# A change to a kernel

A Trainium2 kernel in raw Bass. Each change is traced through the code before it is run; then its result is given, and at the end why.

## The inputs

From the reference program:

~~~python
D_MODEL = 1024
BATCH = 1
SEQ = 512
DEPTH = 2
D_MIX = D_MODEL
CHUNK = 128
A_GROUPS = 4
A_WIDTH = D_MIX // 4
A_HEAD = A_WIDTH // A_GROUPS
B_GROUPS = 4
B_WIDTH = D_MIX // 4
CONV_W = 3
C_HEADS = 4
C_WIDTH = D_MIX // 2
C_HEAD = C_WIDTH // C_HEADS
ROPE_BASE = 10000.0
D_PROJ = 2 * A_WIDTH + 3 * B_WIDTH + 4 * C_WIDTH
D_FF = 2816
MACARON = 0.5
EPS = 1e-6
N_EVEN = (DEPTH + 1) // 2
N_ODD = DEPTH // 2
POOL_DIM = D_MODEL // 2
POOL_WINDOWS = (2, 4, 8, 16)
N_POOL_GROUPS = len(POOL_WINDOWS)
POOL_GROUP_DIM = POOL_DIM // N_POOL_GROUPS
MLA_HEADS = 8
QK_NOPE_DIM = 64
QK_ROPE_DIM = 32
QK_DIM = QK_NOPE_DIM + QK_ROPE_DIM
V_HEAD_DIM = 64
Q_LORA_RANK = 256
KV_LORA_RANK = 128
Q_BLOCK = 128
EVEN_IN_DIM = POOL_DIM + Q_LORA_RANK + KV_LORA_RANK + QK_ROPE_DIM
EVEN_MIX_DIM = POOL_DIM + MLA_HEADS * V_HEAD_DIM
LRU_WIDTH = D_MODEL
LRU_HEADS = 4
LRU_HEAD_DIM = LRU_WIDTH // LRU_HEADS
CONV_WIDTH = 4
LRU_C = 8.0
MEM_TOKENS = 256
MEM_HEADS = 4
RMS_EPS = 1e-6
def setup_inputs(seed=0):
    out = dict(first_inputs(seed))
    for name, value in second_inputs(seed + 1).items():
        if name != "x":
            out[name + "_2"] = value
    return out
def setup_inputs(seed=0):
    import zlib
    import numpy as np
    out = dict(_drawn_inputs(seed))
    spreads = {}
    factors = {'ev_norm_2': 4.138,
     'ev_pool_scale_2': 4.693,
     'ev_q_norm_2': 8.0,
     'ev_kv_norm_2': 8.0,
     'od_norm_2': 4.72,
     'od_b_rgate_2': 8.0,
     'od_b_igate_2': 8.0,
     'xa_norm_x_2': 8.0,
     'xa_norm_mem_2': 8.0,
     'ffn_norm_2': 3.138,
     'final_norm_2': 2.792}
    for name, (base, spread) in spreads.items():
        noise = np.random.default_rng([zlib.crc32(name.encode()), seed]).standard_normal(out[name].shape)
        drawn = base * np.exp(spread * noise) if base else spread * noise
        out[name] = __import__('jax').numpy.asarray(drawn.astype(out[name].dtype))
    for name, factor in factors.items():
        out[name] = (out[name] * factor).astype(out[name].dtype)
    return out
~~~

## The kernel

This version passes the check below. Parts that the changes do not touch are left out, as marked.

~~~python
from contextlib import ExitStack
import numpy as np
import concourse.bass as bass
from concourse import mybir
F32 = mybir.dt.float32
F32R = mybir.dt.float32r
I32 = mybir.dt.int32
ALU = mybir.AluOpType
ACT = mybir.ActivationFunctionType
AX = mybir.AxisListType
P = 128
SEQ = 512
D = 1024
KD = D // P
NB = SEQ // P
# ... lines 16 to 22 left out
MEM = 256
# ... lines 24 to 27 left out
MLA_HEADS = 8
# ... lines 29 to 31 left out
XH = 4
# ... lines 33 to 39 left out
M2_STAGE = 6
# ... lines 41 to 45 left out
    at = 0
# ... lines 47 to 52 left out
    at = 0
# ... lines 54 to 92 left out
U = unit_order()
# ... lines 94 to 102 left out
    "m2_tensor": "fsum kvsum qsum kv_up q_up pool_up",
# ... lines 104 to 122 left out
    def tick(self, name, *event, by=1):
        of = SEMAPHORE.get(name, name)
        self.counts[of] = self.counts.get(of, 0) + by
        self.values[(name, *event)] = self.counts[of]
        return self.handle(of), by
    def at(self, name, *event):
        return self.handle(SEMAPHORE.get(name, name)), self.known[(name, *event)] if self.known else 1
class Memory:
    def __init__(self, nc, ctx):
# ... lines 132 to 140 left out
        self.sq, self.xs, self.sd = sb("sq", SEQ), sb("xs", SEQ), sb("sd", SEQ)
        self.ones, self.ident = sb("ones", P, side="right"), sb("ident", P, side="right")
        self.epsilons, self.later = sb("epsilons", P, side="right"), sb("later", P, side="right")
# ... lines 144 to 146 left out
        self.bank = [ctx.enter_context(nc.psum_tensor(f"bank{n}", [P, 512], F32)) for n in range(8)]
# ... lines 148 to 150 left out
        self.m2 = self.mixer2_tiles()
        self.xa = [self.memory_tiles(a) for a in range(2)]
        self.m3 = self.mixer3_tiles()
    def sb(self, name, cols, dt=F32, side="left"):
# ... lines 155 to 157 left out
        for name, cols, dt in table:
# ... lines 159 to 170 left out
    def mixer1_tiles(self, l):
        return self.scoped(f"m1{l}", [
            ("yh", KD * SEQ, F32R), ("yl", KD * SEQ, F32R), ("ct", SEQ, F32), ("sn", SEQ, F32),
            ("dk", C_HEADS * SEQ, F32), ("ws", 4 * P, F32), ("bs", 2 * P, F32), ("kr", SEQ, F32), ("qr", SEQ, F32),
# ... lines 175 to 178 left out
    def mixer2_tiles(self):
        outer = self.stack
        with ExitStack() as st:
            self.stack = st
            out = self.scoped("m2", [("yh", KD * SEQ, F32R), ("yl", KD * SEQ, F32R)])
            out |= self.group("m2", [
                ("below_ub2", 6 * SEQ, F32), ("ub2", 2 * SEQ, F32), ("below_rot", 6 * SEQ, F32), ("rot", 2 * SEQ, F32),
                ("Q", MLA_HEADS * SEQ, F32), ("K", MLA_HEADS * SEQ, F32),
                ("V", NB * SEQ, F32)])
            out |= self.scoped("m2", [("ch2", SEQ, F32R), ("cl2", SEQ, F32R)])
            out |= self.group("m2", [
                ("pr0", 10 * P, F32), ("pr1", 10 * P, F32), ("pt", 10 * P, F32), ("ub0", SEQ + 16, F32), ("ub1", SEQ + 16, F32),
# ... lines 191 to 196 left out
    def memory_tiles(self, a):
        return self.scoped(f"xa{a}", [
# ... lines 199 to 202 left out
            ("mx0", NB, F32), ("mx1", NB, F32), ("sums0", NB, F32), ("sums1", NB, F32), ("pt", 2 * SEQ, F32),
# ... lines 204 to 216 left out
def seq(t, k, n=SEQ):
    return t[:, k * n:(k + 1) * n]
# ... lines 219 to 227 left out
            return lambda m: M.lc(l, "next", m)
    name, at = {6: ("xax", 0), 7: ("ffn", 0), 8: ("od", 0), 9: ("xax", 8), 10: ("ffn", 8), 11: ("final2", 0)}[i]
    return lambda m: M.rc(name, at + m)
LENS = [SEQ - P * i for i in range(NB)]
OFFS = [sum(LENS[:i]) for i in range(NB)]
# ... lines 233 to 239 stand in the diff
def score_part(bank, i, a=0, b=None):
    at = SCORE_AT[i][1]
    return bank[SCORE_AT[i][0]][:, at + a:at + (WIDE[i] if b is None else b)]
def tensor_program(pe, S, M):
    bank = M.bank
# ... lines 245 to 254 left out
    def part(key, out, pairs, which, first, last, arrive=None):
        u = U[key]
# ... lines 257 to 268 left out
    def unit(key, out, pairs, first=True, last=True, arrive=None):
        u = U[key]
        hi, lo = M.whi[u % SLOTS], M.wlo[u % SLOTS]
        pe.wait_ge(*S.at("hi", u))
        for k, (h, l) in enumerate(pairs):
# ... lines 274 to 278 left out
        for k, (h, l) in enumerate(pairs):
# ... lines 280 to 282 left out
    def high(key, out, arrive=None):
        hi = M.whi[U[key] % SLOTS]
        pe.wait_ge(*S.at("hi", U[key]))
# ... lines 286 to 290 left out
    def low(key, out):
        lo = M.wlo[U[key] % SLOTS]
        pe.wait_ge(*S.at("lo", U[key]))
        for k in range(KD):
            mm = pe.matmul(out, seq(lo, k, P), gx[k][0], start=False, stop=k == KD - 1)
        mm.then_inc(*S.tick("used", U[key]))
    def project(key, out, i=None):
        unit(key, out, gx, arrive=[("gx", i - 1, k) for k in range(KD)] if i is not None else None)
    def product3(out, u, cols, h, l, first, last):
        hi, lo = M.whi[u % SLOTS], M.wlo[u % SLOTS]
        pe.matmul(out, hi[:, cols], h, start=first, stop=False)
        pe.matmul(out, hi[:, cols], l, start=False, stop=False)
        return pe.matmul(out, lo[:, cols], h, start=False, stop=last)
# ... lines 304 to 333 left out
        i, T = F_STAGE[f], M.f[f]
# ... lines 335 to 344 left out
        i, T = M1_STAGE[l], M.m1[l]
# ... lines 346 to 414 left out
    def mixer2():
        T = M.m2
# ... lines 417 to 420 left out
        sums = claim(6, "Rn_root")
# ... lines 422 to 435 left out
        for pair in range(MLA_HEADS // 2):
# ... lines 437 to 449 left out
        for half in range(2):
# ... lines 451 to 539 left out
        for which in ((6, 3), (7,)):
# ... lines 541 to 546 left out
        i, T = XA_STAGE[a], M.xa[a]
# ... lines 548 to 642 left out
        T = M.m3
# ... lines 644 to 679 left out
def scalar_program(act, S, M, T_in):
    bank = M.bank
# ... lines 682 to 689 left out
    def ahead(key):
        split_hi(U[key] + AHEAD)
# ... lines 692 to 695 left out
    def residual(i, keys):
        per, gain = len(keys) // KD, gain_after(M, i)
        if i == M2_STAGE - 1:
            act.wait_ge(*S.at("hidden", 3, KF - 1))
            act.dma_start(M.m2["rsin"][:, :].bitcast(I32), T_in["pos"]).then_inc(*S.tick("pos2", by=16))
        for m in range(KD):
# ... lines 702 to 704 left out
            if i == M2_STAGE - 1 and m == 2:
                for name in ("rsin", "rcos"):
                    act.wait_ge(*S.at("angle", name))
                    act.activation(M.m2[name][:, :], M.m2[name][:, :], ACT.Sin).then_inc(*S.tick("sin", name))
# ... lines 709 to 711 left out
            if i < F_STAGE[5]:
                act.activation(seq(M.gxh, m), seq(M.x, m), ACT.Copy, scale=gain(m)).then_inc(*S.tick("gxh", i, m))
            if i == M2_STAGE - 1:
                act.wait_ge(*S.at("acc2", m - 1))
                act.activation(M.sd[:, :], seq(M.x, m), ACT.Square, scale=M.rc("final1", m)).then_inc(*S.tick("sq2", m))
    def fresh():
        act.wait_ge(*S.at("rcol"))
        for m in range(KD):
            act.wait_ge(*S.at(f"x_tile{m}"))
            act.activation(seq(M.gxh, m), seq(M.x, m), ACT.Copy, scale=M.rc("first", m)).then_inc(
# ... lines 722 to 730 left out
        i, T = F_STAGE[f], M.f[f]
# ... lines 732 to 741 left out
    def mixer1(l):
        i, T = M1_STAGE[l], M.m1[l]
        act.wait_ge(*S.at("gx", i - 1, KD - 1))
        for t, src in ((T["ct"], T_in["cos"]), (T["sn"], T_in["sin"]), (T["dk"], T_in["decay"]),
                       (T["ws"], T_in["ws"][l]), (T["bs"], T_in["bs"][l])):
            act.dma_start(t[:, :], src).then_inc(*S.tick("tables", l, by=16))
# ... lines 748 to 758 left out
        for n in range(2):
            act.wait_ge(*S.at("var", l, n))
            act.activation((T["kr"], T["qr"])[n][:, :], bank[4 + n][:, :], ACT.Sqrt, bias=EPS, scale=1.0 / 64).then_inc(
                *S.tick("vroot", l, n))
        def head_root(h):
# ... lines 764 to 766 left out
            act.activation(T["inv"][:, :], bank[4][:, :], ACT.Sqrt, bias=EPS, scale=1.0 / P).then_inc(
                *S.tick("hroot", l, h))
        for h in range(C_HEADS):
            ahead(("m1", l, 4 + 4 * h))
            if h:
                head_root(h - 1)
            ahead(("m1", l, 5 + 4 * h))
            ahead(("m1", l, 6 + 4 * h))
# ... lines 775 to 777 left out
            act.activation(T["vtok"][:, :], bank[4][:, :], ACT.Copy).then_inc(*S.tick("vtok", l, h))
            ahead(("m1", l, 7 + 4 * h))
# ... lines 780 to 788 left out
        for j in range(2):
            act.wait_ge(*S.at("gturn", l, j))
            act.activation(seq(T["vtg"], j), bank[6 + j][:, :], ACT.Copy).then_inc(*S.tick("vtg", l, j))
        for n in range(20, 26):
            ahead(("m1", l, n))
        residual(i, [("o1", l, m) for m in range(KD)])
    def mixer2():
        T = M.m2
        act.wait_ge(*S.at("gx", M2_STAGE - 1, KD - 1))
        act.dma_start(T["inv"][:, :], T_in["invcnt"]).then_inc(*S.tick("inv2", by=16))
        ahead(("m2", 0))
        act.wait_ge(*S.at("fsum"))
        act.wait_ge(*S.at("acc", M2_STAGE - 1, KD - 1))
        act.activation(M.sq[:, :], bank[6][:, :], ACT.Sqrt, bias=EPS * EPS, scale=1.0 / D).then_inc(*S.tick("Rn_root"))
        root(M2_STAGE)
        ahead(("m2", 2))
        act.wait_ge(*S.at("c", 2))
        act.activation(T["ub0"][:, 0:SEQ], seq(T["Q"], 6), ACT.Square).then_inc(*S.tick("csq2", 2))
        ahead(("m2", 3))
        for j in range(2):
            act.wait_ge(*S.at("c", j))
            act.activation(T[f"ub{1 + j}"][:, 0:SEQ], seq(T["Q"], 4 + j), ACT.Square).then_inc(*S.tick("csq2", j))
        act.wait_ge(*S.at("kvsum"))
        act.activation(seq(T["Q"], 0), bank[7][:, :], ACT.Sqrt, bias=EPS, scale=1.0 / P).then_inc(*S.tick("kvroot"))
        ahead(("m2", 1))
        act.wait_ge(*S.at("cn", 2))
        act.activation(T["ch2"][:, :], seq(T["Q"], 6), ACT.Copy).then_inc(*S.tick("ch", 2))
        act.wait_ge(*S.at("qsum"))
        act.activation(seq(T["Q"], 1), bank[7][:, :], ACT.Sqrt, bias=EPS, scale=0.5 / P).then_inc(*S.tick("qroot"))
        ahead(("m2", 4))
        for j in range(2):
            act.wait_ge(*S.at("cn", j))
            act.activation(T[f"ch{j}"], seq(T["Q"], 4 + j), ACT.Copy).then_inc(*S.tick("ch", j))
        ahead(("kvup",))
        for pair in range(MLA_HEADS // 2):
            act.wait_ge(*S.at("kv_up", pair))
            act.activation(T["K"][0:64, 2 * pair * SEQ:(2 * pair + 1) * SEQ], bank[h_bank(pair)][0:64, :],
                           ACT.Copy).then_inc(*S.tick("knope", pair))
# ... lines 827 to 835 stand in the diff
            act.activation(seq(T["yh"], j), M.sd[:, :], ACT.Copy).then_inc(*S.tick("pooled_hi", j))
        def pool_hi(j):
# ... lines 838 to 854 stand in the diff
                    act.wait_ge(*S.at("q_up", half, 2) if e == 0 else S.at("used", U[("qup", half)]))
# ... lines 856 to 908 stand in the diff
            keep_values(h)
        load_memory(0)
        residual(M2_STAGE, [("o2", m) if m > 1 else None for m in range(KD)])
    def load_memory(a):
        act.dma_start(M.xa[a]["mem"][:, :].rearrange("p (k t) -> p k t", k=KD),
                      T_in["memT"].rearrange("(k p) t -> p k t", p=P)).then_inc(*S.tick("mem", a, by=16))
    def memory(a):
        i, T = XA_STAGE[a], M.xa[a]
        scale = (D // XH) ** -0.5
        def both(kind, h):
            for j in range(2):
                ahead((kind, a, h, j))
        def keep_values(h):
# ... lines 922 to 924 left out
            act.activation(T[f"Vh{h % 2}"][:, :], bank[6][:, :], ACT.Copy).then_inc(*S.tick("Vh", a, h))
        def exponentials(h):
            n = h % 2
            if h > 1:
                act.wait_ge(*S.at("turn3", a, h - 2, 1))
            for s in range(2):
                act.wait_ge(*S.at("mx3", a, h, s))
                for e in range(2):
                    m = 2 * s + e
                    act.activation(seq(T[f"pr{n}"], m, MEM), seq(bank[4 + s], e, MEM), ACT.Exp,
                                   bias=T[f"mx{n}"][:, m:m + 1], scale=scale,
                                   accum_out=T[f"sums{n}"][:, m:m + 1]).then_inc(*S.tick("exp3", a, h, m))
        def turned(h):
            if h:
                act.wait_ge(*S.at("pv3", a, h - 1, 1))
            for s in range(2):
                act.wait_ge(*S.at("turn3", a, h, s))
                act.activation(seq(T["pt"], s), bank[6 + s][:, :], ACT.Copy).then_inc(*S.tick("pt3", a, h, s))
        ahead(("xq", a, 0, 0))
        root(i)
        ahead(("xq", a, 0, 1))
        both("xq", 1)
        act.wait_ge(*S.at("msum", a))
        act.wait_ge(*S.at("rstd", i))
        act.activation(M.sd[:, 0:MEM], bank[7][:, 0:MEM], ACT.Sqrt, bias=EPS, scale=1.0 / D).then_inc(*S.tick("mroot", a))
# ... lines 950 to 953 left out
        exponentials(0)
# ... lines 955 to 957 left out
        exponentials(1)
        turned(0)
        both("xq", 3)
        turned(1)
        both("xk", 2)
        both("xk", 3)
        exponentials(2)
        both("xv", 2)
        exponentials(3)
        keep_values(2)
        turned(2)
        both("xv", 3)
        keep_values(3)
        ahead(("xo", a, 0))
        turned(3)
        residual(i, [("xo", a, m) if m else None for m in range(KD)])
    def mixer3():
        T = M.m3
        root(M3_STAGE)
        act.wait_ge(*S.at("gx", M3_STAGE - 1, KD - 1))
        act.dma_start(T["pos"][:, :], T_in["pos"]).then_inc(*S.tick("pos3", by=16))
        act.wait_ge(*S.at("lam", "ready"))
        act.activation(T["lt"][:, 0:8], T["lt"][:, 0:8], ACT.Exp, scale=-1.0).then_inc(*S.tick("lam_exp"))
        def conv_hi(h, j):
            act.wait_ge(*S.at("cv3", h, j, 2))
            if h > 1:
                act.wait_ge(*S.at("used", U[("m3w", h - 2)]))
            act.activation(seq(T[f"xh{h % 2}"], j), seq(T[f"xc{h % 2}"], j), ACT.Copy).then_inc(*S.tick("xh", h, j))
        def recurrence(h):
            n = h % 2
            act.wait_ge(*S.at("used", U[("m3w", h)]))
# ... lines 989 to 991 left out
            for j in range(2):
                act.activation(seq(T["rr"], j), bank[4 + j][:, :], ACT.Sigmoid,
                               bias=T["hc"][:, 2 * n + j:2 * n + j + 1]).then_inc(*S.tick("sig", h, j))
            for j in range(2):
                act.activation(seq(T["ii"], j), bank[6 + j][:, :], ACT.Sigmoid,
                               bias=T["hc"][:, 4 + 2 * n + j:5 + 2 * n + j]).then_inc(*S.tick("sig", h, 2 + j))
# ... lines 998 to 1002 left out
            for j in range(2):
                act.activation(seq(T["aa"], j), seq(T["rr"], j), ACT.Exp, scale=-1.0).then_inc(*S.tick("decayed", h, j))
# ... lines 1005 to 1015 left out
        for h in (0, 2):
# ... lines 1017 to 1028 left out
            ahead(("m3w", h + 1))
            ahead(("m3g", h + 1, 0))
            ahead(("m3g", h + 1, 1))
# ... lines 1032 to 1035 left out
    for m in range(0, KD, 2):
        act.dma_start(seq(M.x, m), T_in["xT"][m * P:(m + 1) * P, :]).then_inc(*S.tick(f"x_tile{m}", by=16))
    for l in range(DEPTH):
        act.dma_start(M.lcols[l][:, :], T_in["lcols"][l]).then_inc(*S.tick("lcols", by=16))
# ... lines 1040 to 1051 left out
    act.wait_ge(*S.at("rstd", 11))
    act.activation(M.sd[:, 0:NB], bank[7][:, 0:NB], ACT.Sqrt, bias=EPS, scale=1.0 / D).then_inc(*S.tick("root", 12))
    for m in range(0, KD, 2):
        act.wait_ge(*S.at("xo", m))
        act.dma_start(T_in["outT"][m * P:(m + 1) * P, :], seq(M.x, m)).then_inc(*S.tick("out_act", by=16))
# ... lines 1057 to 1065 left out
def bank_plan():
# ... lines 1067 to 1085 left out
    out["c", 2], out["c", 0], out["c", 1], out["rk"] = ring.many(4)
    out["ub", 0], out["ub", 1], out["ub", 2], out["ub", 3] = 4, 7, 3, 7
    for pair in range(MLA_HEADS // 2):
        out["knope", pair] = ring.next()
    for half in range(2):
# ... lines 1091 to 1097 stand in the diff
            ffn(4)
            residual(F_STAGE[4])
            for h in (0, 2):
                for e in range(2):
                    out["xp", h + e, 0], out["xp", h + e, 1] = ring.many(2)
# ... lines 1103 to 1114 left out
def h_bank(h):
    return BANK["knope", h]
def p_bank(j):
    return BANK["pool", j]
def q_bank(half, e):
    return BANK["q", half, e]
def vector_program(dve, S, M):
    bank = M.bank
    def at_bank(*key):
        return bank[BANK[key]]
    def rstd(i):
        dve.wait_ge(*S.at("root", i))
        dve.reciprocal(M.R[:, :], M.sd[:, :]).then_inc(*S.tick("rstd", i))
    def used(*key):
        return S.at("used", U[key])
    def scale_x(m):
        dve.scalar_tensor_tensor(seq(M.x, m), seq(M.x, m), M.rc("final1", m), M.R[:, :], ALU.mult, ALU.mult).then_inc(
            *S.tick("x_scaled", m))
    def rope_angles():
        T = M.m2
# ... lines 1135 to 1144 left out
        dve.tensor_scalar(whole, angle, 1.0 / TWO_PI, 12582912.0, ALU.mult, ALU.add).then_inc(*S.tick("angle", 2))
        dve.wait_ge(*S.at("angle", 2))
        dve.tensor_scalar(whole, whole, -12582912.0, None, ALU.add).then_inc(*S.tick("angle", 3))
        for n, part in enumerate((p1, p2, p3)):
            dve.wait_ge(*S.at("angle", 3 + n))
            dve.scalar_tensor_tensor(angle, whole, -part, angle, ALU.mult, ALU.add).then_inc(*S.tick("angle", 4 + n))
        dve.wait_ge(*S.at("angle", 6))
        dve.tensor_scalar(rsin, angle, 3.141592, -3.141592, ALU.min, ALU.max).then_inc(*S.tick("angle", "rsin"))
        dve.tensor_scalar(angle, angle, float(np.pi / 2), None, ALU.add).then_inc(*S.tick("angle", 7))
# ... lines 1154 to 1156 left out
        dve.tensor_tensor(angle, angle, whole, ALU.add).then_inc(*S.tick("angle", 9))
        dve.wait_ge(*S.at("angle", 9))
        dve.tensor_scalar(angle, angle, 3.141592, -3.141592, ALU.min, ALU.max).then_inc(*S.tick("angle", "rcos"))
    def residual(i, last, scale):
        gain = gain_after(M, i)
        dve.wait_ge(*(S.at("y2", KD - 1) if i == M2_STAGE else S.at("sum", i)))
        dve.memset(M.acc[:, :], 0.0).then_inc(*S.tick("acc", i, -1))
        if i == M2_STAGE - 1:
# ... lines 1165 to 1172 stand in the diff
                dve.wait_ge(*S.at("sin", "rsin"))
                dve.tensor_scalar(M.m2["rsin"][:, :], M.m2["rsin"][:, :], M.rc("sign"), None, ALU.mult).then_inc(
                    *S.tick("rope_table"))
            dve.wait_ge(*used(*last(m)))
            dve.wait_ge(*S.at("acc", i, m - 1))
            if i == M2_STAGE - 1:
                dve.wait_ge(*S.at("acc2", m - 1))
            if i == M2_STAGE:
                dve.wait_ge(*S.at("x_scaled", m))
            elif i:
# ... lines 1183 to 1185 left out
            dve.scalar_tensor_tensor(seq(M.x, m), at_bank("xs", i, m)[:, :], scale, seq(M.x, m), ALU.mult,
                                     ALU.add).then_inc(*S.tick("xs", i, m))
            if i == F_STAGE[5]:
                if m < KD - 1:
                    dve.wait_ge(*S.at("sq", i, m))
                    dve.tensor_tensor(M.acc[:, :], M.acc[:, :], M.sq[:, :], ALU.add).then_inc(*S.tick("acc", i, m))
# ... lines 1192 to 1196 left out
            dve.tensor_tensor(M.acc[:, :], M.acc[:, :], M.sq[:, :], ALU.add).then_inc(*S.tick("acc", i, m))
            if i == M2_STAGE - 1:
                dve.wait_ge(*S.at("acc2", m - 1))
                dve.wait_ge(*S.at("sq2", m))
                dve.tensor_tensor(M.R[:, :], M.R[:, :], M.sd[:, :], ALU.add).then_inc(*S.tick("acc2", m))
    def fresh():
# ... lines 1203 to 1207 left out
        for m in range(1, KD):
# ... lines 1209 to 1211 left out
            dve.tensor_tensor(M.acc[:, :], M.acc[:, :], M.squares[m][:, :],
                              ALU.add).then_inc(*S.tick("acc", -1, m))
    def ffn(f):
        i, T = F_STAGE[f], M.f[f]
        for m in range(KF):
            if m == 0:
                rstd(i)
                dve.wait_ge(*S.at("rstd", i))
# ... lines 1220 to 1236 left out
    def mixer1(l):
        i, T = M1_STAGE[l], M.m1[l]
        def split(src, tile):
            dve.tensor_scalar(seq(T["yh"], tile), src, 1.0, None, ALU.mult).then_inc(*S.tick("y1h", l, tile))
            dve.wait_ge(*S.at("y1h", l, tile))
            dve.tensor_tensor(seq(T["yl"], tile), src, seq(T["yh"], tile).bitcast(F32), ALU.subtract).then_inc(
# ... lines 1243 to 1246 left out
        dve.scalar_tensor_tensor(T["centring"][:, :], M.ones[:, :], -1.0 / P, M.ident[:, :], ALU.mult, ALU.add).then_inc(
            *S.tick("centring", l))
        dve.memset(T["z"][:, 0:2], 0.0).then_inc(*S.tick("z0", l))
        for j in range(4):
            if j == 0:
                rstd(i)
                dve.wait_ge(*S.at("rstd", i))
# ... lines 1254 to 1265 left out
            if j == 2:
                for n in range(2):
                    dve.wait_ge(*S.at("mean", l, n))
                    dve.scalar_tensor_tensor(seq(T["vg"], n), bank[4 + n][:, :], -1.0 / 64, seq(T["vg"], n), ALU.mult,
                                             ALU.add).then_inc(*S.tick("centred", l, n))
# ... lines 1271 to 1288 left out
        def rotate(h, e, out):
# ... lines 1290 to 1300 left out
            dve.tensor_tensor(out[:, :], out[:, :], T["t1"][:, :], ALU.add).then_inc(*S.tick("rope", l, h, e))
        dve.wait_ge(*S.at("rot_table", l))
        for h in range(C_HEADS):
# ... lines 1304 to 1319 left out
            for n, (b, o) in enumerate(((5, 0), (6, 0), (7, 0), (7, 256))):
# ... lines 1321 to 1329 left out
        for j in range(2):
            dve.wait_ge(*S.at("gmix", l, j))
            bias = seq(T["bs"], j, P)[:, None, :].to_broadcast([P, NB, P])
# ... lines 1333 to 1335 left out
            dve.tensor_tensor(T["ga"][:, :].rearrange("p (n t) -> p n t", n=NB),
                              bank[4 + j][:, :].rearrange("p (n t) -> p n t", n=NB), bias, ALU.add).then_inc(
# ... lines 1338 to 1344 left out
        for j in range(2):
# ... lines 1346 to 1357 left out
            for n in (1, 2):
                dve.wait_ge(*S.at("cv", l, j, n - 1))
                dve.scalar_tensor_tensor(cg[:, :], z[:, n:n + SEQ], M.lc(l, "conv", 2 * n + j), cg[:, :], ALU.mult,
                                         ALU.add).then_inc(*S.tick("cv", l, j, n))
# ... lines 1362 to 1369 left out
    def mixer2():
        T = M.m2
        tmp, Rn, pooled = M.xs, M.sq, M.sd
        dve.wait_ge(*S.at("Rn_root"))
        dve.reciprocal(Rn[:, :], Rn[:, :]).then_inc(*S.tick("Rn"))
        dve.wait_ge(*used("m2", 0))
# ... lines 1376 to 1381 stand in the diff
            dve.wait_ge(*S.at("csq2", j))
        dve.tensor_tensor(T["ub1"][:, 0:SEQ], T["ub1"][:, 0:SEQ], T["ub2"][:, 0:SEQ], ALU.add).then_inc(*S.tick("cadd"))
        rest = seq(T["Q"], 0)
        dve.wait_ge(*S.at("kvroot"))
        dve.reciprocal(rest, rest).then_inc(*S.tick("kv_rstd"))
        dve.wait_ge(*S.at("kv_rstd"))
        dve.scalar_tensor_tensor(seq(T["Q"], 6), seq(T["Q"], 6), M.rc("kvn"), rest, ALU.mult, ALU.mult).then_inc(
            *S.tick("cn", 2))
        def latent_lo(j):
            dve.wait_ge(*S.at("ch", j))
            out, hi = (T["cl2"][:, :], T["ch2"][:, :]) if j == 2 else (T[f"cl{j}"], T[f"ch{j}"])
            dve.tensor_tensor(out, seq(T["Q"], 4 + j), hi.bitcast(F32), ALU.subtract).then_inc(*S.tick("latent", j))
        rk = seq(T["Q"], 7)
        dve.wait_ge(*used("m2", 1))
        dve.tensor_tensor(rk, bank[BANK["rk"]][:, :], Rn[:, :], ALU.mult).then_inc(*S.tick("rk"))
        latent_lo(2)
        rest = seq(T["Q"], 1)
        dve.wait_ge(*S.at("qroot"))
        dve.reciprocal(rest, rest).then_inc(*S.tick("q_rstd"))
        dve.wait_ge(*S.at("q_rstd"))
        for j in range(2):
            dve.scalar_tensor_tensor(seq(T["Q"], 4 + j), seq(T["Q"], 4 + j), M.rc("qn", j), rest, ALU.mult,
# ... lines 1404 to 1410 stand in the diff
        dve.tensor_tensor(tmp[64:96, :], rk[96:P, :], T["rsin"][96:P, :], ALU.mult).then_inc(*S.tick("rk_s"))
# ... lines 1412 to 1421 stand in the diff
        def pool_in(j):
            dve.wait_ge(*used("m2", 4 + j))
            dve.wait_ge(*(S.at("pool_in", j - 1) if j else S.at("pads")))
# ... lines 1425 to 1438 stand in the diff
            if j == 0:
                dve.wait_ge(*S.at("inv2"))
            dve.tensor_tensor(T["first"][:, :], src[:, 16:32], seq(T["inv"], j, 16), ALU.mult).then_inc(
                *S.tick("win", j, "head"))
            dve.wait_ge(*S.at("win", j, "head"))
            dve.tensor_tensor(pooled[:, 0:16], T["first"][:, :], T["ub0"][:, 16:32], ALU.subtract).then_inc(
                *S.tick("pool_in", j))
        def pooled_lo(j):
            dve.wait_ge(*S.at("pooled_hi", j))
            dve.tensor_tensor(seq(T["yl"], j), pooled[:, :], seq(T["yh"], j).bitcast(F32), ALU.subtract).then_inc(
                *S.tick("pooled", j))
        def pool_lo(j):
            dve.wait_ge(*S.at("pool_hi", j))
            dve.scalar_tensor_tensor(seq(T["yl"], j), bank[p_bank(j)][:, :], M.rc("pool", j),
                                     seq(T["yh"], j).bitcast(F32), ALU.mult, ALU.subtract).then_inc(
                *S.tick("pool_lo", j))
        def turn_queries(half):
            dve.wait_ge(*S.at("q_up", half, 0))
            if half:
                dve.wait_ge(*S.at("qr0", 3))
            dve.tensor_tensor(T["rot"][:, 0:SEQ], bank[q_bank(half, 0)][:, :], T["rcos"][:, :], ALU.mult).then_inc(
                *S.tick("rot_a", half))
            dve.wait_ge(*S.at("q_up", half, 1))
            dve.tensor_tensor(tmp[:, :], bank[q_bank(half, 1)][:, :], T["rsin"][:, :], ALU.mult).then_inc(
# ... lines 1463 to 1471 stand in the diff
        def maxima(h):
            n = h % 2
            mx = T[f"mx{n}"]
            def top(i, masked):
# ... lines 1476 to 1482 stand in the diff
            pair = bank[1][:, 2 * P:].rearrange("p (a t) -> p a t", a=2)
            dve.tensor_tensor(pair, pair, M.later[:, None, :].to_broadcast([P, 2, P]), ALU.add).then_inc(
                *S.tick("mask2", h, 0))
            dve.wait_ge(*S.at("mx2_raw", h, 3))
# ... lines 1487 to 1493 stand in the diff
            dve.wait_ge(*S.at("mx2_raw", h, 1))
            dve.tensor_scalar(mx[:, 0:3], mx[:, 0:3], -scale, None, ALU.mult).then_inc(*S.tick("mx2", h, 0))
        def normalise(h):
            n = h % 2
            dve.wait_ge(*S.at("exp2", h, 1))
            dve.reciprocal(T[f"sums{n}"][:, :], T[f"sums{n}"][:, :]).then_inc(*S.tick("recip2", h))
            dve.wait_ge(*S.at("recip2", h))
            for i in SCORE_ORDER:
                rows = T[f"pr{h % 2}"][:, ROW_AT[i]:ROW_AT[i] + WIDE[i]]
                dve.tensor_scalar(rows, rows, T[f"sums{n}"][:, i:i + 1], None, ALU.mult).then_inc(*S.tick("pn2", h, i))
        def keep_pair(pair):
            tile = 4 + pair
            dve.wait_ge(*S.at("yf", 2 * pair + 1))
# ... lines 1507 to 1510 left out
        maxima(0)
        normalise(0)
        maxima(1)
        normalise(1)
# ... lines 1515 to 1520 stand in the diff
        maxima(3)
        normalise(3)
# ... lines 1523 to 1528 stand in the diff
        maxima(5)
        normalise(5)
        pool_in(3)
        pool_lo(0)
        maxima(6)
        windows(3)
# ... lines 1535 to 1545 stand in the diff
    def memory(a):
        i, T = XA_STAGE[a], M.xa[a]
        scale = (D // XH) ** -0.5
        rstd(i)
        dve.wait_ge(*S.at("mem", a))
        half = KD * MEM // 2
        for n in range(2):
            part = T["mem"][:, n * half:(n + 1) * half]
            dve.tensor_tensor(T[f"pr{n}"][:, :], part, part, ALU.mult).then_inc(*S.tick("msq", a, n))
        sq = T["pr0"]
        dve.wait_ge(*S.at("msq", a, 1))
        dve.tensor_tensor(sq[:, :], sq[:, :], T["pr1"][:, :], ALU.add).then_inc(*S.tick("msq", a, 2))
        dve.wait_ge(*S.at("msq", a, 2))
        dve.tensor_tensor(sq[:, 0:512], sq[:, 0:512], sq[:, 512:1024], ALU.add).then_inc(*S.tick("msq", a, 3))
        dve.wait_ge(*S.at("msq", a, 3))
        dve.wait_ge(*S.at("sum", i))
        dve.tensor_tensor(M.acc[:, 0:MEM], sq[:, 0:MEM], sq[:, MEM:2 * MEM], ALU.add).then_inc(*S.tick("macc", a))
# ... lines 1563 to 1570 left out
        def queries(h):
            for j in range(2):
# ... lines 1573 to 1575 left out
                dve.wait_ge(*S.at("rstd", i))
# ... lines 1577 to 1592 left out
        def maxima(h):
            n = h % 2
            for s in range(2):
                c = slice(2 * s, 2 * s + 2)
                dve.wait_ge(*S.at("score3", a, h, s))
                dve.tensor_reduce(T[f"mx{n}"][:, c], bank[4 + s][:, :].rearrange("p (a t) -> p a t", a=2), AX.X,
                                  ALU.max).then_inc(*S.tick("mx3_raw", a, h, s))
                dve.wait_ge(*S.at("mx3_raw", a, h, s))
                dve.tensor_scalar(T[f"mx{n}"][:, c], T[f"mx{n}"][:, c], -scale, None, ALU.mult).then_inc(
                    *S.tick("mx3", a, h, s))
        def normalise(h):
            n = h % 2
            dve.wait_ge(*S.at("exp3", a, h, NB - 1))
            dve.reciprocal(T[f"sums{n}"][:, :], T[f"sums{n}"][:, :]).then_inc(*S.tick("recip3", a, h))
            dve.wait_ge(*S.at("recip3", a, h))
            for m in range(NB):
                rows = seq(T[f"pr{n}"], m, MEM)
                dve.tensor_scalar(rows, rows, T[f"sums{n}"][:, m:m + 1], None, ALU.mult).then_inc(
# ... lines 1611 to 1652 left out
    def mixer3():
        T = M.m3
# ... lines 1655 to 1662 left out
        dve.tensor_scalar(w, e, 2.0, None, ALU.add).then_inc(*S.tick("lam", 2))
# ... lines 1664 to 1671 left out
        for n in (15, 13, 11, 9, 7, 5, 3):
            dve.wait_ge(*S.at("series", n + 2, 1))
            dve.tensor_scalar(hc[:, :], hc[:, :], 1.0 / n, None, ALU.add).then_inc(*S.tick("series", n, 0))
# ... lines 1675 to 1690 left out
        def x_tile(h, j):
# ... lines 1692 to 1702 left out
            for k in range(3):
                if k:
                    dve.wait_ge(*S.at("cv3", h, j, k - 1))
                dve.scalar_tensor_tensor(c, xp[:, 2 + k:2 + k + SEQ], col("cw", 8 * (k + 1)), c, ALU.mult,
                                         ALU.add).then_inc(*S.tick("cv3", h, j, k))
# ... lines 1708 to 1712 left out
        def recurrence(h):
            n = h % 2
            for j in range(2):
# ... lines 1716 to 1718 left out
                dve.scalar_tensor_tensor(seq(T["rr"], j), seq(T["rr"], j), sp8[:, h * 2 + j:h * 2 + j + 1], cut[:, :],
                                         ALU.mult, ALU.add).then_inc(*S.tick("la", h, j))
# ... lines 1721 to 1742 left out
            for j in range(2):
                dve.wait_ge(*S.at("drive", h, j))
                dve.wait_ge(*S.at("decayed", h, j))
                dve.tensor_tensor_scan(seq(T["t"], j), seq(T["aa"], j), seq(T["uu"], j), 0.0, ALU.mult,
                                       ALU.add).then_inc(*S.tick("scan", h, j))
# ... lines 1748 to 1800 left out
    dve.reciprocal(M.sd[:, NB:2 * NB], M.sd[:, 0:NB]).then_inc(*S.tick("rstd", 12))
    dve.wait_ge(*S.at("rstd", 12))
# ... lines 1803 to 1810 left out
def pool_program(pool, S, M):
# ... lines 1812 to 1818 left out
    pool.memset(M.later[:, :], 0.0).then_inc(*S.tick("fill", "later"))
    pool.wait_ge(*S.at("fill", "later"))
    pool.affine_select(out=M.later[:, :], in_=M.later[:, :], compare_op=ALU.is_ge, fill=NEG, base=0,
                       pattern=[[-1, P]], channel_multiplier=1).then_inc(*S.tick("masks", "later"))
# ... lines 1823 to 1826 left out
        pool.wait_ge(*S.at("hi", u))
        pool.tensor_tensor(M.wlo[r][:, :], M.raw[r][:, :], M.whi[r][:, :].bitcast(F32), ALU.subtract).then_inc(
            *S.tick("lo", u))
def sync_program(sp, S, M, T_in):
# ... lines 1831 to 1841 stand in the diff
    sp.wait_ge(*S.at("out_sp"))
def build(nc, T_in, known):
    with ExitStack() as ctx:
        S, M = Signals(nc, ctx, known), Memory(nc, ctx)
# ... lines 1846 to 1858 left out
def stream(i):
# ... lines 1860 to 1881 left out
    q = i["ev_w_q_up_2"][0].reshape(2, P, MLA_HEADS, QK)
# ... lines 1883 to 1888 left out
    kv = i["ev_w_kv_up_2"][0].reshape(P, MLA_HEADS, 2, 64).transpose(0, 2, 1, 3).reshape(1, P, UNIT)
# ... lines 1890 to 1910 left out
def tables():
    half = P // 2
# ... lines 1913 to 1960 left out
~~~

## The check

Each version is built for the chip and then run in the instruction-level simulator with its race detector on. The run must end, and the outputs must be finite and agree with the reference within bounds. A version can fail by a data race, a semaphore race, a deadlock, NaN or inf, wrong values, a read of memory that it has not written, or a refusal by the build. The simulator fills memory that was never written with NaN and refuses most reads of bytes that still belong to an earlier tile. The race detector takes semaphore waits and drains, with what follows from them, as order. Queue order serves between TensorE's matmuls and transposes, except in the row-tile case below; on another engine it does not order a compute instruction's write after an earlier compute instruction's read, whatever the distance. It also counts as data races, when nothing orders them, two engines on one PSUM bank and 32-partition quadrant, reads included; two matmuls from different row tiles of one tiling mode into one bank and quadrant; and two Pool instructions in which different Q7 cores both read or both write the same 16 partitions, the cores being counted from each operand's start partition. A wait on an engine's compute instruction covers its earlier compute instructions. Most reads of SBUF or PSUM bytes last written under another tensor's name are refused, padding included.

## Change 1, to the kernel above

~~~diff
--- before.py
+++ after.py
@@ -233,7 +233,7 @@
 ROW_AT = [P * i * (i + 1) // 2 for i in range(NB + 1)]
 WIDE = [(i + 1) * P for i in range(NB)]
 COL_AT = (0, 4 * P, 8 * P, 7 * P)
-SCORE_AT = ((1, 3 * P), (0, 0), (1, 0), (2, 0))
+SCORE_AT = ((1, 3 * P), (2, 0), (1, 0), (0, 0))
 TURN_AT = ((4, 0), (5, 0), (4, 0), (5, 3 * P))
 SCORE_ORDER = (3, 2, 0, 1)
 TURN_COPIES = ((0, 0, 4 * P), (4 * P, 1, 4 * P), (8 * P, 2, 2 * P))
@@ -827,9 +827,6 @@
         for n in range(NB):
             act.wait_ge(*S.at("kv_up", NB + n) if n < NB - 1 else S.at("used", U[("kvup",)]))
             act.activation(seq(T["V"], n), bank[5 + n % 2][:, :], ACT.Copy).then_inc(*S.tick("V", n))
-        act.wait_ge(*S.at("rk_turned"))
-        for h in range(MLA_HEADS):
-            act.dma_start(T["K"][64:96, h * SEQ:(h + 1) * SEQ], seq(T["Q"], 7)[64:96, :]).then_inc(*S.tick("kr2", by=16))
         ahead(("qup", 0))
         def pooled_hi(j):
             act.wait_ge(*S.at("pool_in", j))
@@ -838,17 +835,12 @@
             act.wait_ge(*(S.at("pool_up", j) if j < 3 else S.at("used", U[("poolw",)])))
             act.activation(seq(T["yh"], j), bank[p_bank(j)][:, :], ACT.Copy, scale=M.rc("pool", j)).then_inc(
                 *S.tick("pool_hi", j))
-        pooled_hi(0)
         for j in range(3):
             act.wait_ge(*S.at("latent", j))
         for half in range(2):
-            act.wait_ge(*S.at("rot_q", half))
             if half:
                 ahead(("qup", 1))
-                act.wait_ge(*S.at("kr2"))
-            for e in range(4):
-                act.dma_start(T["Q"][64:96, (half * 4 + e) * SEQ:(half * 4 + e + 1) * SEQ],
-                              T["rot"][32 * e:32 * e + 32, 0:SEQ]).then_inc(*S.tick(f"qr{half}", e, by=16))
+                pooled_hi(0)
             for e in range(4):
                 h, b, rows = half * 4 + e, bank[q_bank(half, 2 + e // 2)], slice(e % 2 * 64, e % 2 * 64 + 64)
                 if e % 2 == 0:
@@ -856,53 +848,55 @@
                 act.activation(T["Q"][0:64, h * SEQ:(h + 1) * SEQ], b[rows, :], ACT.Copy).then_inc(
                     *S.tick("qnope", half, e))
         scale = QK ** -0.5
-        def exponentials(h):
+        def exponential(h, i):
             n = h % 2
-            if h > 1:
-                act.wait_ge(*S.at("turn2", h - 2, 2))
-            for i in SCORE_ORDER:
-                act.wait_ge(*S.at("mx2", h, i // 3))
-                act.activation(T[f"pr{h % 2}"][:, ROW_AT[i]:ROW_AT[i] + WIDE[i]], score_part(bank, i), ACT.Exp,
-                               bias=T[f"mx{n}"][:, i:i + 1], scale=scale, accum_out=T[f"sums{n}"][:, i:i + 1]).then_inc(
-                    *S.tick("exp2", h, i))
-        def turned(h):
-            if h:
-                act.wait_ge(*S.at("pv2", h - 1))
-            for to, j, cols in TURN_COPIES:
-                act.wait_ge(*S.at("turn2", h, j))
-                b, at = TURN_AT[j]
-                act.activation(T["pt"][:, to:to + cols], bank[b][:, at:at + cols], ACT.Copy).then_inc(
-                    *S.tick("pt2", h, j))
+            act.wait_ge(*S.at("mx2", h, i // 3))
+            act.activation(T[f"pr{n}"][:, ROW_AT[i]:ROW_AT[i] + WIDE[i]], score_part(bank, i), ACT.Exp,
+                           bias=T[f"mx{n}"][:, i:i + 1], scale=scale, accum_out=T[f"sums{n}"][:, i:i + 1]).then_inc(
+                *S.tick("exp2", h, i))
+        def turned(h, n):
+            to, j, cols = TURN_COPIES[n]
+            act.wait_ge(*S.at("turn2", h, j))
+            b, at = TURN_AT[j]
+            act.activation(T["pt"][:, to:to + cols], bank[b][:, at:at + cols], ACT.Copy).then_inc(*S.tick("pt2", h, j))
         def keep_values(h):
             n = h % 2
             act.wait_ge(*S.at("pv2", h))
             if h > 1:
                 act.wait_ge(*S.at("y2", 4 + (h - 2) // 2))
             act.activation(M.acc[n * 64:n * 64 + 64, :], bank[6][0:64, :], ACT.Copy).then_inc(*S.tick("yf", h))
-        exponentials(0)
+        for i in SCORE_ORDER:
+            exponential(0, i)
         ahead(("m2", 5))
         for h in range(MLA_HEADS):
-            turned(h)
+            if h:
+                act.wait_ge(*S.at("pv2", h - 1))
+                act.wait_ge(*S.at("turn2", h - 1, 2))
+            turned(h, 0)
+            turned(h, 1)
+            if h + 1 < MLA_HEADS:
+                exponential(h + 1, 3)
+                exponential(h + 1, 2)
+            turned(h, 2)
+            if h + 1 < MLA_HEADS:
+                exponential(h + 1, 0)
+                exponential(h + 1, 1)
             if h == 1:
                 ahead(("m2", 6))
+                pooled_hi(1)
             elif h == 2:
                 ahead(("m2", 7))
-            elif h == 4:
-                ahead(("poolw",))
-            elif h == 6:
-                pooled_hi(3)
-                ahead(("o2", 0))
-            if h + 1 < MLA_HEADS:
-                exponentials(h + 1)
-            if h == 1:
-                pooled_hi(1)
             elif h == 3:
                 pooled_hi(2)
             elif h == 4:
+                ahead(("poolw",))
                 pool_hi(0)
             elif h == 5:
                 pool_hi(1)
                 pool_hi(2)
+                ahead(("o2", 0))
+            elif h == 6:
+                pooled_hi(3)
             elif h == 7:
                 pool_hi(3)
                 ahead(("o2", 1))
@@ -1091,7 +1085,7 @@
         for e in range(4):
             out["q", half, e] = ring.next()
     out["pool", 0], out["pool", 1], out["pool", 2], out["pool", 3] = 3, 7, 3, 3
-    for m, b in enumerate((7, 2, 1, 0, 3, 7, 2, 1)):
+    for m, b in enumerate((7, 0, 1, 2, 3, 7, 0, 1)):
         out["xs", M2_STAGE, m] = b
     for a in range(2):
         if a:
@@ -1165,8 +1159,6 @@
             dve.wait_ge(*S.at("hidden", 3, KF - 1))
             dve.memset(M.R[:, :], 0.0).then_inc(*S.tick("acc2", -1))
         for m in range(KD):
-            if i == M2_STAGE and m:
-                scale_x(m)
             if i == M2_STAGE - 1 and m == 1:
                 rope_angles()
             if i == M2_STAGE - 1 and m == 4:
@@ -1376,6 +1368,8 @@
         dve.wait_ge(*S.at("Rn"))
         dve.tensor_tensor(seq(T["Q"], 6), at_bank("c", 2)[:, :], Rn[:, :], ALU.mult).then_inc(*S.tick("c", 2))
         for j in range(2):
+            if j:
+                rstd(M2_STAGE)
             dve.wait_ge(*used("m2", 2 + j))
             dve.tensor_tensor(seq(T["Q"], 4 + j), at_bank("c", j)[:, :], Rn[:, :], ALU.mult).then_inc(*S.tick("c", j))
         for j in range(2):
@@ -1404,7 +1398,10 @@
                                      ALU.mult).then_inc(*S.tick("cn", j))
         latent_lo(0)
         latent_lo(1)
-        rstd(M2_STAGE)
+        for pair in range(MLA_HEADS // 2):
+            dve.wait_ge(*S.at("kv_up", pair))
+            dve.tensor_scalar(T["K"][0:64, (2 * pair + 1) * SEQ:(2 * pair + 2) * SEQ], bank[h_bank(pair)][64:P, :], 1.0,
+                              None, ALU.mult).then_inc(*S.tick("knope_odd", pair))
         dve.wait_ge(*S.at("rk"))
         dve.wait_ge(*S.at("sin", "rcos"))
         dve.wait_ge(*S.at("rope_table"))
@@ -1412,10 +1409,6 @@
         dve.tensor_tensor(rk[64:96, :], rk[64:96, :], T["rcos"][64:96, :], ALU.mult).then_inc(*S.tick("rk_c"))
         dve.wait_ge(*S.at("rk_c"))
         dve.tensor_tensor(rk[64:96, :], rk[64:96, :], tmp[64:96, :], ALU.add).then_inc(*S.tick("rk_turned"))
-        for pair in range(MLA_HEADS // 2):
-            dve.wait_ge(*S.at("kv_up", pair))
-            dve.tensor_scalar(T["K"][0:64, (2 * pair + 1) * SEQ:(2 * pair + 2) * SEQ], bank[h_bank(pair)][64:P, :], 1.0,
-                              None, ALU.mult).then_inc(*S.tick("knope_odd", pair))
         dve.wait_ge(*S.at("qsum"))
         for j in range(3):
             dve.memset(T[f"ub{j}"][:, 0:16], 0.0).then_inc(*S.tick("pads"))
@@ -1425,14 +1418,14 @@
             dve.tensor_tensor(T["ub0"][:, 16:], at_bank("ub", j)[:, :], Rn[:, :], ALU.mult).then_inc(*S.tick("ub", j))
         def windows(j):
             dve.wait_ge(*S.at("ub", j))
-            src, n = T["ub0"], 1
             for lev in range(j + 1):
-                dst = T[f"ub{1 + lev % 2}"]
+                n, src, dst = 1 << lev, T[f"ub{(lev + 1) % 2 + 1 if lev else 0}"], T[f"ub{1 + lev % 2}"]
                 lo = 2 * n - 1
                 dve.tensor_tensor(dst[:, lo:SEQ + 16], src[:, lo:SEQ + 16], src[:, lo - n:SEQ + 16 - n], ALU.add).then_inc(
                     *S.tick("win", j, lev))
                 dve.wait_ge(*S.at("win", j, lev))
-                src, n = dst, 2 * n
+        def means(j):
+            n, src = 2 << j, T[f"ub{1 + j % 2}"]
             dve.wait_ge(*(S.at("pooled", j - 1) if j else S.at("rstd", M2_STAGE)))
             dve.scalar_tensor_tensor(pooled[:, :], src[:, 16:SEQ + 16], 1.0 / n, T["ub0"][:, 16:], ALU.mult,
                                      ALU.subtract).then_inc(*S.tick("win", j, "mean"))
@@ -1463,9 +1456,10 @@
                 *S.tick("rot_b", half))
             dve.wait_ge(*S.at("rot_b", half))
             dve.tensor_tensor(T["rot"][:, 0:SEQ], T["rot"][:, 0:SEQ], tmp[:, :], ALU.add).then_inc(*S.tick("rot_q", half))
+        turn_queries(0)
         pool_in(0)
         windows(0)
-        turn_queries(0)
+        means(0)
         pooled_lo(0)
         turn_queries(1)
         scale = QK ** -0.5
@@ -1476,7 +1470,7 @@
                 dve.wait_ge(*S.at("mask2", h, masked))
                 dve.reduce_max(mx[:, i:i + 1], score_part(bank, i), AX.X).then_inc(*S.tick("mx2_raw", h, i))
             dve.wait_ge(*S.at("score2", h, 3))
-            dve.tensor_tensor(bank[2][:, 3 * P:], bank[2][:, 3 * P:], M.later[:, :], ALU.add).then_inc(
+            dve.tensor_tensor(bank[0][:, 3 * P:], bank[0][:, 3 * P:], M.later[:, :], ALU.add).then_inc(
                 *S.tick("mask2", h, 3))
             top(3, 3)
             dve.wait_ge(*S.at("score2", h, 0))
@@ -1487,7 +1481,7 @@
             dve.tensor_scalar(mx[:, 3:4], mx[:, 3:4], -scale, None, ALU.mult).then_inc(*S.tick("mx2", h, 1))
             top(2, 0)
             dve.wait_ge(*S.at("score2", h, 1))
-            dve.tensor_tensor(bank[0][:, P:2 * P], bank[0][:, P:2 * P], M.later[:, :], ALU.add).then_inc(
+            dve.tensor_tensor(bank[2][:, P:2 * P], bank[2][:, P:2 * P], M.later[:, :], ALU.add).then_inc(
                 *S.tick("mask2", h, 1))
             top(0, 0)
             top(1, 1)
@@ -1515,6 +1509,7 @@
         pool_in(1)
         maxima(2)
         windows(1)
+        means(1)
         normalise(2)
         keep_pair(0)
         pooled_lo(1)
@@ -1523,6 +1518,7 @@
         pool_in(2)
         maxima(4)
         windows(2)
+        means(2)
         normalise(4)
         keep_pair(1)
         pooled_lo(2)
@@ -1535,11 +1531,15 @@
         normalise(6)
         pool_lo(1)
         pool_lo(2)
+        means(3)
         maxima(7)
         keep_pair(2)
         pooled_lo(3)
+        scale_x(0)
+        scale_x(1)
         normalise(7)
-        scale_x(0)
+        for m in range(2, KD):
+            scale_x(m)
         pool_lo(3)
         keep_pair(3)
         residual(M2_STAGE, lambda m: ("o2", m), 1.0)
@@ -1831,11 +1831,25 @@
     sp.dma_start(M.rcol[:, :], T_in["rcols"]).then_inc(*S.tick("rcol", by=16))
     for m in range(1, KD, 2):
         sp.dma_start(seq(M.x, m), T_in["xT"][m * P:(m + 1) * P, :]).then_inc(*S.tick(f"x_tile{m}", by=16))
+    def turned_queries(half):
+        sp.wait_ge(*S.at("rot_q", half))
+        for e in range(4):
+            sp.dma_start(M.m2["Q"][64:96, (half * 4 + e) * SEQ:(half * 4 + e + 1) * SEQ],
+                         M.m2["rot"][32 * e:32 * e + 32, 0:SEQ]).then_inc(*S.tick(f"qr{half}", e, by=16))
     for u in range(NU):
         r = u % SLOTS
         if u >= SLOTS:
             sp.wait_ge(*S.at("lo", u - SLOTS))
         sp.dma_start(M.raw[r][:, :], T_in["stream"][u]).then_inc(*S.tick(f"loaded{r}", u, by=16))
+        if u == U[("m2", 7)]:
+            sp.wait_ge(*S.at("rk_turned"))
+            sp.dma_start(M.m2["K"][64:96, :].rearrange("p (h t) -> p h t", h=MLA_HEADS),
+                         seq(M.m2["Q"], 7)[64:96, :][:, None, :].to_broadcast([32, MLA_HEADS, SEQ])).then_inc(
+                *S.tick("kr2", by=16))
+            turned_queries(0)
+        if u == U[("poolw",)]:
+            sp.wait_ge(*S.at("kr2"))
+            turned_queries(1)
     for m in range(1, KD, 2):
         sp.wait_ge(*S.at("xo", m))
         sp.dma_start(T_in["outT"][m * P:(m + 1) * P, :], seq(M.x, m)).then_inc(*S.tick("out_sp", by=16))
~~~

### Trace

**Step 1. The hunks in order.**
- `SCORE_AT`: score 1 moves from bank 0 to bank 2, and score 3 from bank 2 to bank 0.
- Scalar mixer2: the eight `kr2` DMAs and the eight `qr` DMAs leave the Activation queue. `pooled_hi(0)` moves behind `ahead(("qup", 1))`.
- Scalar attention: `exponential(h, i)` and `turned(h, n)` are interleaved over `pr`, `pt`, `sums`, `mx`, banks 4 and 5. Waits on `pv2` and `turn2` are hoisted.
- `bank_plan`: `xs` of M2 swaps banks 0 and 2.
- Vector residual: `scale_x(m)` leaves the loop.
- Vector mixer2: `rstd(M2_STAGE)` moves between `c` 0 and `c` 1. The `knope_odd` loop moves ahead of the rope of `rk`. `windows` is split into `windows` and `means`. `turn_queries(0)` moves ahead of `pool_in(0)`. Mask banks are swapped, and `scale_x(0..7)` surround `normalise(7)`.
- Sync: one broadcast `kr2` DMA, plus `turned_queries(0)` after unit (m2,7) and `turned_queries(1)` after (poolw).

**Step 2. Do the bank swaps agree?** Score 3 is four blocks wide at bank 0, columns 0:512; its diagonal block is 384:512, and the mask writes `bank[0][:, 3 * P:]`. Score 1 is at bank 2, and its mask writes `bank[2][:, P:2 * P]`. The pair mask stays on bank 1, columns 256:512. For `xs`, m=1 was score 3's bank and still is (2 became 0), and m=3 was score 1's bank and still is. The matmul waits are left out, so the first claim of banks 0 and 2 after the q products cannot be read.

**Step 3. Is the `kr2` broadcast legal?** The destination is `K[64:96, :]` viewed as `p h t`, with partitions in dim 0. The source repeats with a zero step on dim 1, which a source may do. Each destination element is named once: 32 × 8 × 512. The increment is 16, and the waits take the last value from `known`.

**Step 4. Can SP starve the weight stream?** The `ahead` calls give the order kvup, qup0, qup1, (m2,5), (m2,6), (m2,7), poolw, o2. With qup0 = a, (m2,7) = a+4 and poolw = a+5. After a+4, SP waits for `rk_turned` and `rot_q` 0; these need kvup and qup0, both loaded. After a+5 it waits for `rot_q` 1. This needs DVE past `pooled_lo(0)`, hence scalar past `ahead(("qup", 1))`, which splits unit a+1+AHEAD. That stays loaded for AHEAD up to 4. AHEAD's value is left out; a small one causes no cycle.

**Step 5. Are the Q tiles free for SP's writes?** `turned_queries(0)` writes `Q[64:96]` of heads 0 to 3 after `rot_q` 0, which covers DVE's earlier reads of `rest` in tiles 0 and 1. `turned_queries(1)` reaches tile 7, where `rk` lies; `sp.wait_ge(*S.at("kr2"))` stands before it. For half 1, `turn_queries(1)` rewrites `rot` only after `dve.wait_ge(*S.at("qr0", 3))`. These four DMAs share a semaphore, but the last value demands all 64 increments.

**Step 6. Does the early `rstd` overwrite anything live?** It reads `M.sd` after `root` and writes `M.R`. The scalar `root(M2_STAGE)` precedes the `c` waits, so there is no circle. `means(0)` waits for `rstd` before it rewrites `sd`.

**Step 7. `tmp` after the reordering.** `tmp` is `M.xs`. The rope of `rk` writes `tmp[64:96, :]` (`rk_s`), waits for `rk_c`, then issues `dve.tensor_tensor(rk[64:96, :], rk[64:96, :], tmp[64:96, :], ALU.add)` with tick `rk_turned`. This last instruction reads `tmp[64:96]`. `turn_queries(0)` later writes `tmp[:, :]` on all 128 partitions with tick `rot_b` 0. What orders that write after that read?

Before the change, `pool_in(0)` stood between them with `dve.wait_ge(*(S.at("pool_in", j - 1) if j else S.at("pads")))`. The `pads` memsets come after `rk_turned` on DVE, so that wait covered it; the `win` waits covered it again. The `knope_odd` ticks also came after `rk_turned`.

After the change the DVE stream is:
1. `rk_turned`, reading `tmp[64:96]`
2. wait `qsum`
3. three `pads` memsets
4. wait `q_up` 0,0
5. write `rot`
6. wait `q_up` 0,1
7. write `tmp`

No wait on a DVE tick stands between items 1 and 7. The rule of the check is that queue order on this engine does not order a write after an earlier read.

**Step 8. Could `q_up` carry the order indirectly?** `qsum` precedes the scalar `qroot`, which DVE waited for before `cn`, so it is older than `rk_turned`. `q_up` 0 needs the latents, which also precede it. If its banks are reused from the knope products, the claim waits for `knope_odd`, but that loop now stands before `rk_turned`. The scalar wait on `rk_turned` was removed. SP now waits for it, but only after it has issued (m2,7), and the qup0 product needs no later unit. The printed `pooled_hi(0)` path comes later as well. The matmul waits are left out, but no printed edge leads from `rk_turned` to `q_up` 0,1. The suspicion stands: an unordered write after read on `M.xs` partitions 64 to 95.

**Step 9. Is the second turn exposed in the same way?** `turn_queries(1)` rewrites `tmp` after `rot_q` 0 read it. Here `pool_in(0)` lies between, and its `pads` and `win` waits are issued after `rot_q` 0. The `pads` memset ticks are older than `rot_q`, but `win` 0,0 is younger and is waited for. This pair is ordered.

**Step 10. The attention interleave.** `exponential(h + 1, ...)` writes `pr` last read by `turn2` of h-1, and the new wait on `turn2(h - 1, 2)` covers it. `sums` follows, since those turns need `pn2`. For h=0, `pr1` is fresh. At h=6, `exponential(7, 3)` needs `maxima(7)`, which follows `pool_lo(2)`; `pool_hi(2)` was issued at h=5. `pooled_lo(3)` needs `pooled_hi(3)`, which scalar issues after `exponential(7, 1)` and before `turned(7, 0)`, so `normalise(7)` is reached. Whether scores of h+1 precede the values product of h on TensorE is in left-out lines.

**Step 11. `scale_x`.** It rewrites `x` in place, and the residual still waits for `x_scaled` m. The previous residual's scalar reads are covered by the `sq2` waits. This closes.

**Step 12. Weighing.** The values look unchanged, because DVE would probably run the two accesses in sequence anyway. The race detector would still flag the `tmp` pair in mixer2, ahead of any attention doubt. A deadlock through the hidden TensorE order, or a hidden wait that rescues `tmp`, is the lesser possibility. The forecast is a data race on `M.xs` between the read of `rk_turned` and the write of `rot_b` 0.

Verdict before the run: it fails with a data race (chance of passing: 17 in 100).

### Result

The version failed with a data race.

~~~text
RaceCondition: Single-core race (core 0)
WRITE(xs) without proper synchronization with prior op READ(xs) which is DVE instruction #920, but this WRITE is only synchronized with DVE instructions through #919.
Prior Instruction I-24793 : DVE TensorTensor wait:S[m2_vector]>=42 out=[dt.float32@m2_Q_set+265728:[[4096, 32], [1, 512]]] in=[dt.float32@m2_Q_set+265728:[[4096, 32], [1, 512]], dt.float32@xs_set+32768:[[512, 32], [1, 512]]] op=AluOpType.add  update:S[m2_vector]++1
Current Instruction I-24801 : DVE TensorTensor wait:S[m2_tensor]>=12 out=[dt.float32@xs_set:[[512, 128], [1, 512]]] in=[dt.float32@bank1_set:[[512, 128], [1, 512]], dt.float32@m2_rsin_set:[[512, 128], [1, 512]]] op=AluOpType.mult  update:S[m2_vector]++1
~~~

## Trying a fix

Steps 7 and 8 found it. READ #920 is `rk_turned` on `xs` partitions 64 to 95; the write is `rot_b` 0, covered only through #919, `rk_c`. A DVE wait on `rk_turned` before `turn_queries(0)` restores the order and keeps the new sequence. Step 9 holds for half 1.

~~~diff
--- before.py
+++ after.py
@@ -1457,4 +1457,5 @@
             dve.wait_ge(*S.at("rot_b", half))
             dve.tensor_tensor(T["rot"][:, 0:SEQ], T["rot"][:, 0:SEQ], tmp[:, :], ALU.add).then_inc(*S.tick("rot_q", half))
+        dve.wait_ge(*S.at("rk_turned"))
         turn_queries(0)
         pool_in(0)
~~~

The wait makes the read of `tmp[64:96]` finish before `turn_queries(0)` writes all of `tmp`. Its tick is issued earlier on DVE and depends on nothing later, so it adds no circle, tick or memory. The open risk is a fault the first one hid: the left-out TensorE lines may order scores of the next head or the swapped banks differently from the new scalar interleave. A pass is somewhat more likely than not. Chance of passing: 66 in 100.

The patched version passed the check.

The pass confirms that `rk_turned` was the missing order, and that no second fault stops this version in the check; it was not run on a chip. The wait cures the fault and keeps every hunk of the change. It gives up only the freedom to write `rot` before the add ends. Directly before the `rot_b` multiply, for half 0, would be the tightest place. The change's other hunks were not tested alone.

## Why change 1 failed

The deciding rule is the check's: on any engine but TensorE, and so on VectorE, queue order does not order a compute instruction's write after an earlier compute instruction's read, whatever the distance. The passing kernel had the `pads` and `win` waits, on ticks younger than the add's, before the first turn.

Probably only the checker objects. The Trainium skill's page "PSUM — Partial Sum Buffer" calls VectorE's queue strict FIFO, and four DVE instructions separate the pair. Its page "VectorE: DVE Perf Modes" says that one intervening DVE op removed even a stale read-after-write, a different hazard from this one. The patch adds a real order that the check demands, but on this reading it probably changes no value on a chip.

The trace in hindsight. Step 7 decided it: it listed the DVE stream between the two accesses, found no DVE tick awaited, and named the waits that had protected the pair. The failing run bears that out.

Step 8 rested partly on left-out matmul waits; the result settles that no hidden edge through `q_up` covers the read. Steps 2, 4 and 10 left hidden TensorE waits and AHEAD open. The failing run does not settle them, but the patched version passes the check with those lines unchanged, so they bring no deadlock or race there. Step 12's "DVE would probably run the two accesses in sequence anyway" is a guess that no run shows.

To carry over. When a block is moved ahead of another on an engine other than TensorE, list the waits in the block it overtakes, and check whether they were the only cover between an earlier read of a tile and the moved block's write to it.
